# A change to a kernel

A Trainium2 kernel in Tile. Each change is traced through the code before it is run; then its result is given, and at the end why.

## The inputs

From the reference program:

~~~python
D_MODEL = 1024
BATCH = 1
SEQ = 2048
DEPTH = 1
CHUNK = 64
D_MIX = D_MODEL
D_SSM = D_MIX // 2
D_ATT = D_MIX - D_SSM
SSM_GROUP = 16
N_SSM_GROUPS = D_SSM // SSM_GROUP
SSM_STATE = 64
HEAD_DIM = 64
N_HEADS = D_ATT // HEAD_DIM
LEFT_CHUNKS = 8
BAND = (LEFT_CHUNKS + 1) * CHUNK
MAX_REL = 128
D_FF = -(-8 * D_MODEL // (3 * 256)) * 256
D_IN = D_SSM + 3 * D_ATT
EPS = 1e-6
DT_MIN = 1e-3
DT_MAX = 1e-1
kernel_name = "hymba_s5_chunked_attention_block"
_drawn_inputs = setup_inputs
def setup_inputs(seed: int = 0) -> dict:
    key = jax.random.key(seed)
    ks = jax.random.split(key, 24)
    f32 = jnp.float32
    L, G, P, H = DEPTH, N_SSM_GROUPS, SSM_STATE, SSM_GROUP
    def nrm(k, shape, scale):
        return jax.random.normal(k, shape, f32) * scale
    def gain(k, n):
        return 1.0 + 0.05 * jax.random.normal(k, (L, n), f32)
    lam_re = -0.5 + 0.01 * jax.random.normal(ks[3], (L, G, P), f32)
    lam_im = math.pi * jnp.arange(P, dtype=f32)[None, None, :] + 0.01 * jax.random.normal(ks[4], (L, G, P), f32)
    log_dt = jax.random.uniform(ks[5], (L, G), f32, math.log(DT_MIN), math.log(DT_MAX))
    return {
        "x": jax.random.normal(ks[0], (BATCH, SEQ, D_MODEL), f32),
        "norm_mix_g": gain(ks[1], D_MODEL),
        "w_in": nrm(ks[2], (L, D_MODEL, D_IN), D_MODEL ** -0.5),
        "ssm_lam_re": lam_re,
        "ssm_lam_im": lam_im,
        "ssm_log_dt": log_dt,
        "ssm_b_re": nrm(ks[6], (L, G, P, H), (2.0 * H) ** -0.5),
        "ssm_b_im": nrm(ks[7], (L, G, P, H), (2.0 * H) ** -0.5),
        "ssm_c_re": nrm(ks[8], (L, G, H, P), (2.0 * P) ** -0.5),
        "ssm_c_im": nrm(ks[9], (L, G, H, P), (2.0 * P) ** -0.5),
        "ssm_d": nrm(ks[10], (L, G, H), 1.0),
        "ssm_w_glu": nrm(ks[11], (L, D_SSM, D_SSM), D_SSM ** -0.5),
        "ssm_b_glu": nrm(ks[12], (L, D_SSM), 0.02),
        "attn_rel_bias": nrm(ks[13], (L, N_HEADS, 2 * MAX_REL + 1), 0.5),
        "norm_ssm_out_g": gain(ks[14], D_SSM),
        "norm_att_out_g": gain(ks[15], D_ATT),
        "w_out": nrm(ks[16], (L, D_MIX, D_MODEL), D_MIX ** -0.5),
        "norm_ffn_g": gain(ks[17], D_MODEL),
        "w_gate": nrm(ks[18], (L, D_MODEL, D_FF), D_MODEL ** -0.5),
        "w_up": nrm(ks[19], (L, D_MODEL, D_FF), D_MODEL ** -0.5),
        "w_down": nrm(ks[20], (L, D_FF, D_MODEL), D_FF ** -0.5),
        "norm_final_g": 1.0 + 0.05 * jax.random.normal(ks[21], (D_MODEL,), f32),
    }
def setup_inputs(seed=0):
    import zlib
    import numpy as np
    out = dict(_drawn_inputs(seed))
    spreads = {}
    factors = {'ssm_lam_re': 200.0,
     'ssm_b_glu': 8.0,
     'ssm_lam_im': 35.184,
     'ssm_log_dt': 40.232,
     'ssm_b_re': 49.168,
     'ssm_b_im': 49.328,
     'ssm_c_re': 49.432,
     'ssm_c_im': 49.312}
    for name, (base, spread) in spreads.items():
        noise = np.random.default_rng([zlib.crc32(name.encode()), seed]).standard_normal(out[name].shape)
        drawn = base * np.exp(spread * noise) if base else spread * noise
        out[name] = __import__('jax').numpy.asarray(drawn.astype(out[name].dtype))
    for name, factor in factors.items():
        out[name] = (out[name] * factor).astype(out[name].dtype)
    return out
~~~

## The kernel

This version passes the check below. Parts that the changes do not touch are left out, as marked.

~~~python
import math
from contextlib import ExitStack
from itertools import chain, cycle, islice
import concourse.bass as bass
import concourse.tile as tile
from concourse import mybir
from concourse.masks import make_identity
F32 = mybir.dt.float32
F32R = mybir.dt.float32r
I32 = mybir.dt.int32
AF = mybir.ActivationFunctionType
ALU = mybir.AluOpType
AX = mybir.AxisListType
P = 128
SEQ, D = 2048, 1024
KT = D // P
DS = 512
NG, CH, NS = 32, 16, 64
NPR = NG // 2
L = 8
NC = SEQ // L
GB, GP = 4, 2
H, HD = 8, 64
SB = 512
NSB = SEQ // SB
FF = 2816
NF = FF // P
HALF = 1024
EPS = 1e-6
LAG = 2
WB = 3
OPEN, GSTART = 119, 122
R1 = 13
SGB = 2
ON_POOL = 2, 5, 7
RA1, RA2 = 2, 12
QS = 4, 5, 6, 7, 0, 1, 2, 3
HTA = -12, -9
HTS = -8, -6
HTP = 2
LIGHT = 0.8
SL = 1
LPH = 2
V0 = 0, 4
DB, XB = 3, 2
SW = 15
CUT = -8, -2, 2, 7, 13, 19, 24
CUTL = -8, -2, 2, 7, 13, 19, 23
ORDER = "sptf"
PINA = True
YL = 8
YX = 9
X1B = 6
TAIL = (0, 512), (512, 256), (768, 256)
MAGIC = 12582912.0
F2 = NF // 2
SB_, CB_, GB_ = 5, 5, 10
DG = 3
DGROUPS = (3, 3, 3, 2), (3, 3, 3)
LATER = 230
TAILF = 9, 10, 20, 21
class Ordered:
    def __init__(self, tc):
        self.tc = tc
    def matmul(self, *a, **b):
        return self.tc.keep_in_program_order(self.tc.nc.tensor.matmul(*a, **b))
    def transpose(self, *a, **b):
        return self.tc.keep_in_program_order(self.tc.nc.tensor.transpose(*a, **b))
class Pinned:
    def __init__(self, tc, eng):
        self.tc, self.eng = tc, eng
    def __getattr__(self, name):
        f = getattr(self.eng, name)
        return lambda *a, **b: self.tc.keep_in_program_order(f(*a, **b))
class K:
    def __init__(self, tc, io):
        self.tc, self.nc, self.io = tc, tc.nc, io
        self.n = 0
        self.te = Ordered(tc)
        self.ta = self.te if PINA else tc.nc.tensor
        self.V, self.A, self.Q = (Pinned(tc, e) for e in (tc.nc.vector, tc.nc.scalar, tc.nc.sync))
    def pk(self):
        return self.tc.alloc_tile_pool(name="pk", bufs=1, side="right", reuse_waits="tile")
    def t(self, pool, tag, shape, dt=F32, **kw):
        self.n += 1
        return pool.tile(list(shape), dt, tag=tag, name=f"{tag}_{self.n}", **kw)
def f32(ap):
    return ap.bitcast(F32)
def newton(k, pool, ps, n, w, V=None):
    V = V or k.nc.vector
    v, f, y, o = (k.t(pool, t, [P, w], bufs=2) for t in ("nv", "nf", "ny", "no"))
    V.tensor_scalar(v[:], ps, 1.0 / n, EPS, op0=ALU.mult, op1=ALU.add)
    V.tensor_copy(f[:], v[:].bitcast(I32))
    V.tensor_scalar(f[:], f[:], -0.5, 1597463007.0, op0=ALU.mult, op1=ALU.add)
    V.tensor_copy(y[:].bitcast(I32), f[:])
    V.tensor_scalar(v[:], v[:], -0.5, None, op0=ALU.mult)
    for a, b in ((y, o), (o, y), (y, o)):
        V.tensor_tensor(f[:], a[:], a[:], op=ALU.mult)
        V.tensor_tensor(f[:], f[:], v[:], op=ALU.mult)
        V.scalar_tensor_tensor(b[:], f[:], 1.5, a[:], op0=ALU.add, op1=ALU.mult)
    return o
def tok_sums(k, te, ps, c, sq):
    for i in range(4):
        te.matmul(ps[:, c + i : c + i + 1], sq[:, i * P : (i + 1) * P], k.ones[:], start=True, stop=True)
def spread(k, te, pb, o, c):
    for i in range(4):
        te.transpose(pb[:, i * P : (i + 1) * P], o[:, c + i : c + i + 1].to_broadcast([P, P]), k.ident[:])
def rstd_steps(k, te, psum, pool, tag, sq, n, out, **kw):
    nt = out.shape[-1] // P
    ps = k.t(psum, *tag, **kw)
    sqs = sq if isinstance(sq, list) else [sq]
    for i in range(nt):
        for m, sq in enumerate(sqs):
            te.matmul(ps[:, i : i + 1], sq[:, i * P : (i + 1) * P], k.ones[:], start=m == 0, stop=m == len(sqs) - 1)
    with k.tc.high_priority():
        o = newton(k, pool, ps[:, :nt], n, nt)
    yield
    pb = k.t(psum, *tag, **kw)
    for i in range(nt):
        te.transpose(pb[:, i * P : (i + 1) * P], o[:, i : i + 1].to_broadcast([P, P]), k.ident[:])
    k.nc.scalar.copy(out, pb[:, : nt * P])
    yield
def mm3(te, out, whi, wlo, xhi, xlo, first, last, **kw):
    te.matmul(out, whi, xhi, start=first, stop=False, **kw)
    te.matmul(out, whi, xlo, start=False, stop=False, **kw)
    te.matmul(out, wlo, xhi, start=False, stop=last, **kw)
def split(k, hi, lo, raw, lo_eng=None, hi_eng=None):
    nc = k.nc
    (hi_eng or nc.scalar).copy(hi, raw)
    (lo_eng or nc.gpsimd).tensor_tensor(lo, raw, f32(hi), op=ALU.subtract)
def ssm_prologue(k, ident, S):
    tc, nc, io = k.tc, k.nc, k.io
    V = nc.vector
    with tc.tile_pool(name="pro", bufs=1) as p:
# ... lines 135 to 148 left out
        def sm(dt=F32):
            cnt[0] += 1
            return k.t(p, f"s{cnt[0]}", [P, NPR], dt)
        def ts(in0, s1, s2=None, op0=ALU.mult, op1=ALU.add):
            o = sm()
            if s2 is None:
                V.tensor_scalar(o[:], in0[:], s1, None, op0=op0)
            else:
                V.tensor_scalar(o[:], in0[:], s1, s2, op0=op0, op1=op1)
            return o
        def tt(a, b, op):
            o = sm()
            V.tensor_tensor(o[:], a[:], b[:], op=op)
            return o
        def stt(a, s, b, op0, op1):
            o = sm()
            V.scalar_tensor_tensor(o[:], a[:], s, b[:], op0=op0, op1=op1)
            return o
        def rnd(a, s):
            m = ts(a, s, MAGIC, ALU.mult, ALU.add)
            return ts(m, MAGIC, None, ALU.subtract)
        def poly(r, cs):
            o = ts(r, cs[0], cs[1])
            for c in cs[2:]:
                o = tt(o, r, ALU.mult)
                o = ts(o, c, None, ALU.add)
            return o
        def pow2(kk):
            f = ts(kk, 127.0, 8388608.0, ALU.add, ALU.mult)
            i = sm(I32)
            V.tensor_copy(i[:], f[:])
            return i
# ... lines 181 to 225 left out
        V.reciprocal(rden[:], den[:])
        a1 = ts(ar, 1.0, None, ALU.subtract)
        fr = tt(tt(tt(a1, lr, ALU.mult), tt(ai, li, ALU.mult), ALU.add), rden, ALU.mult)
        fi = tt(tt(tt(ai, lr, ALU.mult), tt(a1, li, ALU.mult), ALU.subtract), rden, ALU.mult)
        def cmul(our, oui, xr, xi, yr, yi, shape, neg=False, eng=V, tag="cm"):
            n = math.prod(shape)
            w = 576 if eng is V else 64
            ops = (ALU.add, ALU.subtract) if neg else (ALU.subtract, ALU.add)
            def v(m):
                a = k.t(p, tag + m, [P, w])[:, :n]
                if len(shape) == 3:
                    return a.rearrange("p (a b c) -> p a b c", a=shape[0], b=shape[1])
                return a.rearrange("p (a b) -> p a b", a=shape[0])
# ... lines 239 to 243 left out
        def transposes(pk, b_, wt):
            bst = k.t(pk, "bst", [P, 8, 2, NS], bufs=2)
            for q in range(4):
                ps = k.t(k.pro_psum, "pp", [P, 512])[:].rearrange("p (a b) -> p a b", a=4)
                for c in range(2):
                    k.te.transpose(ps[:, c, :], wt[c][:, q].rearrange("p j c -> p (j c)"), ident[:])
                nc.scalar.copy(bst[:, 2 * q : 2 * q + 2].rearrange("p g c n -> p c g n"), ps[:, :2].rearrange("p c (g n) -> p c g n", g=2))
                if q % 2:
                    yield
            nc.gpsimd.dma_start(S["bst"][b_], bst[:].rearrange("p g c n -> p (g c n)"))
        bbr, bbi = k.t(p, "bbr", [P, NPR, CH]), k.t(p, "bbi", [P, NPR, CH])
        def bc(a, n):
            return a.unsqueeze(2).to_broadcast([P, NPR, n])
# ... lines 257 to 261 left out
        V.tensor_copy(pi[:, :, 1:2], ai[:].unsqueeze(2))
        def extend(tr, ti, base, n, **kw):
            def b(a):
                return a[:, :, base : base + 1].to_broadcast([P, NPR, n])
            o = 1 if tr.shape[2] == 9 else 0
            cmul(tr[:, :, base + 1 : base + 1 + n], ti[:, :, base + 1 : base + 1 + n],
                 tr[:, :, o : o + n], ti[:, :, o : o + n], b(tr), b(ti), [NPR, n], **kw)
        extend(pr, pi, 1, 1)
        extend(pr, pi, 2, 2)
        extend(pr, pi, 4, 4)
        def pc(a, qs, n):
            return a[:, qs, :n].unsqueeze(3).to_broadcast([P, 4, n, CH])
        def rc(a, qs):
            return a[:, qs, L - 1 :: -1].unsqueeze(3).to_broadcast([P, 4, L, CH])
        def cc(a, qs, n):
            return a[:, qs].unsqueeze(2).to_broadcast([P, 4, n, CH])
# ... lines 278 to 280 left out
        yield
        def products(out, n, xr, xi, yr, yi, neg):
            ops = (ALU.add, ALU.subtract) if neg else (ALU.subtract, ALU.add)
            t1, t2 = (k.t(p, m, [P, 576])[:, : 64 * n].rearrange("p (a b c) -> p a b c", a=4, b=n) for m in ("cm1", "cm2"))
            for o, op, y1, y2 in ((out[0], ops[0], yr, yi), (out[1], ops[1], yi, yr)):
                k.V.tensor_tensor(t1, xr, y1, op=ALU.mult)
                yield
                k.V.tensor_tensor(t2, xi, y2, op=ALU.mult)
                yield
                k.V.tensor_tensor(o, t1, t2, op=op)
                yield
        def pair(n):
            ts = [k.t(p, f"vw{i}", [P, 576], bufs=4)[:, : 64 * n] for i in range(2)]
            return ts, [t.rearrange("p (a b c) -> p a b c", a=4, b=n) for t in ts]
        for b_ in range(4):
            qs = slice(4 * b_, 4 * b_ + 4)
            _, vt = pair(9)
            yield from products(vt, 9, pc(pr, qs, 9), pc(pi, qs, 9), cc(cr, qs, 9), cc(ci, qs, 9), True)
            for g2 in range(2):
                for c in range(2):
# ... lines 301 to 303 left out
        for b_ in range(4):
            qs = slice(4 * b_, 4 * b_ + 4)
            _, wt = pair(L)
            yield from products(wt, L, rc(pr, qs), rc(pi, qs), cc(bbr, qs, L), cc(bbi, qs, L), False)
            wts.append(wt)
        a8 = S["a8"]
        G, kw = nc.gpsimd, dict(eng=nc.gpsimd, tag="cp")
        G.tensor_copy(a8[:, 0, :, 0:1], pr[:, :, 8:9])
        G.tensor_copy(a8[:, 1, :, 0:1], pi[:, :, 8:9])
        for b_ in (0, 1, 3):
            extend(a8[:, 0], a8[:, 1], b_, b_ + 1, **kw)
        G.tensor_copy(a8[:, :, :, 8:9], a8[:, :, :, 7:8])
        for b_ in (0, 1, 3):
            extend(a8[:, 0, :, 8:], a8[:, 1, :, 8:], b_, b_ + 1, **kw)
        for n, e in enumerate((0, 7, 15)):
            G.tensor_scalar(S["sw"][:, n, 0, :], a8[:, 1, :, e], -1.0, None, op0=ALU.mult)
# ... lines 320 to 331 left out
        for b_ in range(4):
            vgs.append(k.t(pk, "vg", [P, 8, P], bufs=4))
            nc.sync.dma_start(vgs[b_][:], S["v"].rearrange("q g c n m -> (c n) (q g) m")[:, 8 * b_ : 8 * b_ + 8, :P])
        yield
# ... lines 336 to 350 left out
RING = "hi0x", "lo0x", "hi1x", "lo1x", "hi2x", "lo2x", "xt", "xt"
def u_phase(k, ident, S, aw, front):
    tc, nc, io = k.tc, k.nc, k.io
    with ExitStack() as cx:
        po = cx.enter_context(tc.tile_pool(name="uo", side="right", bufs=1, reuse_waits="tile"))
        p1 = cx.enter_context(tc.tile_pool(name="u1", side="right", bufs=1, reuse_waits="tile"))
        psum = cx.enter_context(tc.tile_pool(name="ups", bufs=6, space=bass.MemoryType.PSUM, reuse_waits="tile"))
        psum2 = cx.enter_context(tc.tile_pool(name="ups2", bufs=2, space=bass.MemoryType.PSUM, reuse_waits="tile"))
        k.pro_psum = psum2
        wh, wl = k.t(p1, "wuh", [P, KT, DS], F32R), k.t(p1, "wul", [P, KT, DS], F32R)
        rsn = S["rsn"][:].rearrange("p (c j) -> p j c", j=L)
        te, V, A, Q = k.te, k.V, k.A, k.Q
        X, ST, pbs = {}, {}, {}
        def ring(q):
            return k.t(aw, RING[q], [P, SB], bufs=2 if q > 5 else 1)
        def pair(b, q):
            pool, x = (po, "o") if b % 2 else (aw, "")
            return tuple(k.t(pool, f"{n}{q}{x}", [P, 512], F32R) for n in ("hi", "lo"))
        def load(b):
            xts = [ring(q) for q in range(KT)]
            for q, xt in enumerate(xts):
                Q.dma_start(xt[:], io["xp"][q * P : (q + 1) * P, 2 * b : 2 * b + 2, :].rearrange("p j c -> p (j c)"))
            return xts
        def operands(b, xts, work=0, each=None):
            X[b] = []
            for q, xt in enumerate(xts):
                hi, lo = pair(b, q)
                A.copy(hi[:], xt[:])
                V.tensor_tensor(lo[:], xt[:], f32(hi[:]), op=ALU.subtract)
                X[b].append((hi, lo))
                do(work)
                if each:
                    each(q)
# ... lines 384 to 399 left out
        def squares(b):
            ST[b] = ss = k.t(p1, "ss", [P, 4], bufs=4)
            for i in range(2):
                xn = k.t(aw, "w", [P, 2, D], bufs=WB)
                Q.dma_start(xn[:], io["x"].rearrange("(h p j) d -> j h p d", p=P, j=L)[2 * b + i].rearrange("h p d -> p h d"))
                for h in range(2):
                    A.activation(xn[:, h], xn[:, h], AF.Square, accum_out=ss[:, 2 * i + h : 2 * i + h + 1])
        def mm(b, f, ps, q):
            fs = slice(f * P, (f + 1) * P)
            mm3(te, ps[:], wh[:, q, fs], wl[:, q, fs], X[b][q][0][:], X[b][q][1][:], q == 0, q == KT - 1)
        def sums(b):
            ST[b] = newton(k, p1, ST[b][:], D, 4, V)
        def spread_(b):
            ps = k.t(psum2, "pp", [P, 512])
            spread(k, te, ps, ST[b], 0)
            pbs[b] = pb = k.t(p1, "pb", [P, 512], bufs=3)
            A.copy(pb[:], ps[:])
            A.copy(rsn[:, 2 * b : 2 * b + 2, :], pb[:].rearrange("p (j c) -> p j c", j=2))
        def evac(b, f, ps):
            us = k.t(p1, "us", [P, 2, NC], bufs=4)
            V.tensor_tensor(us[:], ps[:].rearrange("p (j c) -> p j c", j=2), pbs[b][:].rearrange("p (j c) -> p j c", j=2), op=ALU.mult)
            nc.gpsimd.dma_start(S["u"][f * P : (f + 1) * P, 2 * b : 2 * b + 2, :], us[:])
        def group(b, f, roots=None):
            ps = k.t(psum, "ps", [P, 512])
            for q in range(KT):
                if q == 4 and roots is not None:
                    spread_(roots)
                mm(b, f, ps, q)
            return ps
        def evacs(b, pss):
            for f in range(4):
                evac(b, f, pss[f])
        pss = [k.t(psum, "ps", [P, 512]) for _ in range(4)]
        pro = ssm_prologue(k, ident, S)
        def do(n):
            for _ in range(n):
                next(pro)
# ... lines 437 to 449 left out
        held = now + [group(1, 2), group(1, 3)]
# ... lines 451 to 458 left out
        held = now + [group(2, 2), group(2, 3, 2)]
# ... lines 460 to 468 left out
def ssm_unit(k, p, psum, S, b, eng):
    nc = k.nc
    F = GB * CH
    U = k.t(p, "U", [P, GB, NC])
    def load(out, in_):
        ins = nc.sync.dma_start(out, in_)
        if b == 0:
            k.tc.keep_in_program_order(ins)
# ... lines 477 to 488 left out
    X = k.t(p, "X", [P, 2, GP, NC])
    for q in range(GP):
        ps = k.t(psum, "pj", [P, 2, NC], bufs=2)
# ... lines 492 to 501 left out
    def step(dst, src, e, n):
        ar = a8[:, 0, qs, (0, 7, 15)[e]].unsqueeze(1).to_broadcast([P, 2, GP]).unsqueeze(3).to_broadcast([P, 2, GP, n])
        aw = S["sw"][:, e, :, qs].unsqueeze(3).to_broadcast([P, 2, GP, n])
        t = k.t(p, "st1", [P, 2, GP, NC // 8])
        t2 = k.t(p, "st2", [P, 2, GP, NC // 8])
        eng.tensor_tensor(t[:, :, :, :n], src, ar, op=ALU.mult)
        eng.tensor_tensor(t2[:, :, :, :n], src[:, ::-1], aw, op=ALU.mult)
        eng.tensor_tensor(dst, dst, t[:, :, :, :n], op=ALU.add)
        eng.tensor_tensor(dst, dst, t2[:, :, :, :n], op=ALU.add)
    def carry(dst, end, i0, n):
        for c in range(2):
            for e in range(2):
                t = k.t(p, "fx", [P, GP, NC // 8, 7])[:, :, :n]
                pw = a8[:, c if e == 0 else 1 - c, qs, i0 : i0 + 7].unsqueeze(2).to_broadcast([P, GP, n, 7])
                eng.tensor_tensor(t, end[:, e].unsqueeze(3).to_broadcast([P, GP, n, 7]), pw, op=ALU.mult)
                eng.tensor_tensor(dst[:, c], dst[:, c], t, op=ALU.subtract if e == 1 and c == 0 else ALU.add)
            yield
# ... lines 519 to 532 left out
    XG = k.XG
# ... lines 534 to 539 left out
    Y = k.t(p, "X", [P, GB, NC])
    for q in range(GP):
        ps = k.t(psum, "pj", [P, 2, NC], bufs=2)
# ... lines 543 to 551 left out
SSM_N = YL + GP + 7 + 7 + 3 + 4  + YX + GP
class Unit:
    def __init__(self, gen, n, s0, s1, pre=0, done=0, light=1):
        self.gen, self.n, self.s0, self.s1, self.pre, self.done = gen, n, s0, s1, pre, done
        self.room = lambda a, b: sum(light if s % 4 == LPH else 1 for s in range(a, b))
    def advance(self, s):
        if s < self.s0 - self.pre:
            return
        want = 1
        if s >= self.s0:
            want += math.ceil((self.n - 1) * self.room(self.s0, s + 1) / self.room(self.s0, self.s1) - 1e-9)
        if s >= self.s1 - 1:
            want = self.n + 1
        while self.done < want:
            self.done += 1
            if next(self.gen, self) is self:
                self.done = 1 << 30
def att_phase(k, ident, S):
    tc, nc, io = k.tc, k.nc, k.io
    with ExitStack() as cx:
        aw = tc.alloc_tile_pool(name="aw", reuse_waits="tile", bufs=1, side="right")
        hT, vts, qk, keep = {}, {}, {}, {}
        def load_w(sb, n):
            w = k.t(aw, "w", [P, 2, 1024], F32R, bufs=WB)
            if sb == 0:
                raw = k.t(aw, "raw", [P, 1024], bufs=2)
                pin = n in (0, 4)
                (k.Q if pin else nc.sync).dma_start(raw[:], io["w_qk"][n] if n < 8 else io["w_v"][n - 8])
                split(k, w[:, 0], w[:, 1], raw[:], k.V if pin else k.wlo_eng, k.A if pin else None)
                keep[n] = w
            else:
                nc.sync.dma_start(f32(w[:]), S["ws"][n])
            return w[:, 0], w[:, 1]
        def keep_w(n):
            if n in keep:
                (k.Q if n in (0, 4) else nc.sync).dma_start(S["ws"][n], f32(keep.pop(n)[:]))
        def hT_unit(sb, q0=0, q1=KT):
# ... lines 589 to 591 left out
            V, A, Q = (k.V, k.A, k.Q) if sb == 0 else (nc.vector, nc.scalar, nc.sync)
            def load(q):
                if q < q1:
                    x = RING[q] if sb == 0 and q < 2 * DB else None
                    xts[q] = k.t(aw, x, [P, SB]) if x else k.t(aw, "xt", [P, SB], bufs=XB)
                    Q.dma_start(xts[q][:], io["xt"][q * P : (q + 1) * P, ts])
# ... lines 598 to 600 left out
            def low(q):
                V.tensor_tensor(lo[q][:], xts[q][:], f32(hi[q][:]), op=ALU.subtract)
# ... lines 603 to 658 left out
        QK_N = 1 + 2 * KT
# ... lines 660 to 684 left out
        V_N = 1 + 4 * 4
# ... lines 686 to 688 left out
        def load_nb(h):
            nb = k.t(aa, "nb", [P, 640], bufs=2)
            nc.sync.dma_start(nb[:], S["nbm"][h])
            return nb
# ... lines 693 to 760 left out
        def pv_scale(st):
            sb, pr, _, _ = st
            ya, rb = yas[sb, pr], rbs.pop((sb, pr))
            pb = k.t(psum, "pj", [P, 512], bufs=2)
            for i in range(4):
                k.ta.transpose(pb[:, i * P : (i + 1) * P], rb[:, i].rearrange("p h d -> p (h d)"), ident[:])
            nc.vector.tensor_tensor(ya[:], ya[:], pb[:], op=ALU.mult)
            nc.sync.dma_start(S["ya"][sb, pr * P : (pr + 1) * P, :], ya[:])
        st_head, yas, sums, rbs = {}, {}, {}, {}
        steps = [(sb, pr, hh, qp) for sb in range(NSB) for pr in range(4) for hh in range(2) for qp in range(4)]
        first = qk_unit(0, 0)
        def table():
            corner = k.t(aw, "corner", [64, 64])
            nc.gpsimd.memset(corner[:], 1e30)
            k.Q.dma_start(S["nbm"][:], bass.AP(S["nb"].tensor, S["nb"].offset + 1, [[768, H], [1, P], [1, 640]]))
            for m in range(2):
                k.Q.dma_start(S["nbm"][:, m * 64 : m * 64 + 64, m * 576 : m * 576 + 64].rearrange("h p c -> p h c"), corner[:].unsqueeze(1).to_broadcast([64, H, 64]))
        def operands():
            for _ in hT_unit(0):
                pass
            table()
        pro = u_phase(k, ident, S, aw, (lambda: next(first), operands))
        pfs = cx.enter_context(tc.tile_pool(name="apf", bufs=2, space=bass.MemoryType.PSUM, reuse_waits="tile"))
        pps = k.pro_psum = tc.alloc_tile_pool(name="apro", bufs=6, space=bass.MemoryType.PSUM, reuse_waits="tile")
# ... lines 785 to 791 left out
        pv = cx.enter_context(tc.tile_pool(name="av", reuse_waits="tile", bufs=8))
        aa = cx.enter_context(tc.tile_pool(name="aa", reuse_waits="tile", bufs=1))
        sp = tc.alloc_tile_pool(name="ssm", reuse_waits="tile", bufs=1)
        psum = cx.enter_context(tc.tile_pool(name="aps", bufs=1, space=bass.MemoryType.PSUM, reuse_waits="tile"))
        psum2 = cx.enter_context(tc.tile_pool(name="aps2", bufs=1, space=bass.MemoryType.PSUM, reuse_waits="tile"))
        units = []
        for sb in range(NSB):
            g0 = sb * 32
            C = CUT if sb < NSB - 1 else CUTL
# ... lines 801 to 810 left out
        N = len(steps)
# ... lines 812 to 831 left out
PY, PZ = 8, 1
MIX_N = 17 + PY + PZ
def mix_phase(k, S, bank):
    tc, nc, io = k.tc, k.nc, k.io
    te = k.te
    with ExitStack() as cx:
        rx = ExitStack()
        my = rx.enter_context(tc.tile_pool(name="my", reuse_waits="tile", bufs=1, side="right"))
        mz = rx.enter_context(tc.tile_pool(name="mz", reuse_waits="tile", bufs=1, side="right"))
# ... lines 841 to 844 left out
        BIG = ("big", [P, 1024])
        W, Wg = {}, {}
        def load_wg():
            for q in range(4):
                wgh, wgl = Wg[q] = k.t(my, f"wgh{q}", [P, DS], F32R), k.t(my, f"wgl{q}", [P, DS], F32R)
                raw = k.t(mz, "sg", [P, DS], bufs=SGB)
                nc.sync.dma_start(raw[:], io["w_glu"][q * P : (q + 1) * P, :])
                split(k, wgh[:], wgl[:], raw[:], nc.vector)
        def load_wo(n, pool, tag, **kw):
            raw = k.t(pool, tag, [P, 1024], **kw)
            nc.sync.dma_start(raw[:], io["w_out"][QS[n] * P : (QS[n] + 1) * P, :])
            return raw
        def split_wo(raws):
            for n, q in enumerate(QS):
                W[q] = k.t(mx, f"woh{q}", [P, D], F32R), k.t(mx, f"wol{q}", [P, D], F32R)
                raw = raws[n] if n < len(raws) else load_wo(n, wr, "xt")
                split(k, W[q][0][:], W[q][1][:], raw[:], nc.vector if n % 2 else nc.gpsimd)
        def squares(src):
            sq = k.t(mz, "sq", [P, SB], bufs=2)
            for f in range(4):
                if f == 0:
                    nc.scalar.activation(sq[:], src[f], AF.Square)
                else:
                    t = k.t(mz, "sg", [P, SB], bufs=SGB)
                    nc.scalar.activation(t[:], src[f], AF.Square)
                    (nc.gpsimd if f == 2 else nc.vector).tensor_tensor(sq[:], sq[:], t[:], op=ALU.add)
            return sq
# ... lines 872 to 892 left out
        def load_a(b, sb):
            b.ya = [k.t(mw, f"ya{f}", [P, SB])[:] for f in range(4)]
            for f in range(4):
                nc.sync.dma_start(b.ya[f], S["ya"][sb, f * P : (f + 1) * P])
            b.sqa = squares(b.ya)
        def glu(b, bank, late=False):
            def by8(a):
                return a.rearrange("p (a b) -> p a b", a=L)
# ... lines 901 to 919 left out
        def rstd1(b, c, ps):
            tok_sums(k, te, ps, 0, b.sqs if c else b.sqa)
            with tc.high_priority():
                b.o[c] = newton(k, mz, ps[:, :4], DS, 4)
        def rstd2(b, c, pb):
            for f, (y, g) in enumerate(zip((b.ya, b.ys)[c], (ga, gs)[c : c + 1] * 4)):
                nc.vector.scalar_tensor_tensor(y, y, g[:, f : f + 1], pb, op0=ALU.mult, op1=ALU.mult)
        def big():
            return k.t(psum, *BIG)
        def norm(b, n):
            ps = big()
            pcs = [ps[:, 512 * c : 512 * c + 512] for c in range(2)]
            if n:
                for c in range(2):
                    spread(k, te, pcs[c], b.o[c], 0)
            for c in range(2):
                (rstd2 if n else rstd1)(b, c, pcs[c])
        def mixed(b, c):
            for n, (q, y) in enumerate(zip(QS[4 * c : 4 * c + 4], (b.ya, b.ys)[c])):
                mt = k.t(mx, f"m{q}", [P, 2, SB], F32R)
                mh, ml = b.m[q] = mt[:, 0], mt[:, 1]
                split(k, mh, ml, y, nc.gpsimd if n % 2 else nc.vector)
# ... lines 942 to 966 left out
        def next_block(sb):
            b = load(sb)
            load_a(b, sb)
            for _ in glu(b, big):
                pass
            return b
        def pre_tiles():
            while True:
                for f in range(4):
                    for m in "hl":
                        yield k.t(my, f"g{m}{f}", [P, SB])
                t = k.t(my, "yr", [P, 4, L, 128])[:].rearrange("p a b c -> p (a b c)")
                for i in range(8):
                    yield t[:, i * SB : (i + 1) * SB]
        load_wg()
        yield
        mw = rx.enter_context(tc.tile_pool(name="mw", reuse_waits="tile", bufs=2, side="right"))
        wr = rx.enter_context(tc.tile_pool(name="wr", reuse_waits="tile", bufs=2, side="right"))
# ... lines 985 to 1000 left out
        def bk():
            nonlocal psum
            psum = k.psum
            return bank() if psum is None else big()
# ... lines 1005 to 1008 left out
        psum, mx = k.psum, k.mx
# ... lines 1010 to 1015 left out
        for sb in range(NSB):
# ... lines 1017 to 1030 left out
            for n in range(4):
# ... lines 1032 to 1038 left out
                if n in (0, 1) and xr:
                    next(xr)
                if n in (1, 2) and sb + 1 < NSB:
                    norm(nxt, n - 1)
                for _ in range(PRE0.get((sb, n), 0)):
                    next(pre)
                if (sb, n) == (NSB - 1, 1):
                    rx.close()
                    k.ga1 = tc.alloc_tile_pool(name="ga1", reuse_waits="tile", bufs=1, side="right")
                    k.gr = tc.alloc_tile_pool(name="gr", reuse_waits="tile", bufs=2, side="right")
                    wr = cx.enter_context(tc.tile_pool(name="wr2", reuse_waits="tile", bufs=2, side="right"))
                    k.hT = build(k, S, 0, k.ga1, EARLY)
            if sb < NSB - 1:
                xr = rstd_steps(k, te, psum, k.mf, BIG, b.sa[:], D, S["rsn"][:, sb * SB : (sb + 1) * SB])
            if sb == 1:
                pre = pre_steps(k, S, 0, pre_tiles().__next__, True)
            k.last = b.sa[:]
            b = nxt
B11, B21, T2, T1, T3, B22, T4 = range(7)
EARLY, LATE = (B11, T1, T2, B21, T3), (B22, T4)
PRE0 = {(2, 1): 1, (2, 2): 1, (2, 3): 1, (3, 0): 2, (3, 1): 1}
def in_turn(n, load, first, second):
    for q in range(n + 1):
        if q:
            second(q - 1)
        if q < n:
            load(q)
            yield
            first(q)
        yield
def weight_steps(k, S, tile, tile1):
    nc = k.nc
    V = nc.vector
    st = {}
    def put(f, n, a):
        nc.sync.dma_start(S["wc"][f, n], a[:])
    def load(f):
        st[f] = []
        for r, c in ((0, 0), (0, 1), (F2, 0), (F2, 1)):
            a = tile()
            nc.sync.dma_start(a[:], k.io["w_down"][(f + r) * P : (f + r + 1) * P, c * 512 : (c + 1) * 512])
            st[f].append(a)
    def first(f):
        a11, a21, a12, a22 = st[f]
        for n, a in ((B11, a11), (B21, a12), (T4, a22)):
            put(f, n, a)
        s1 = tile1()
        V.tensor_tensor(s1[:], a21[:], a22[:], op=ALU.add)
        put(f, T1, s1)
        V.tensor_tensor(a21[:], a11[:], a21[:], op=ALU.subtract)
        put(f, T3, a21)
        st[f].append(s1)
    def second(f):
        a11, _, a12, _, s1 = st.pop(f)
        V.tensor_tensor(a11[:], s1[:], a11[:], op=ALU.subtract)
        put(f, T2, a11)
        V.tensor_tensor(a12[:], a12[:], a11[:], op=ALU.subtract)
        put(f, B22, a12)
    for m, f in enumerate(TAILF):
        k.Q.dma_start(S["wt"][m], k.io["w_down"][f * P : (f + 1) * P, :])
    yield from in_turn(F2, load, first, second)
def pre_steps(k, S, hf, tile, deep, tile1=None):
    nc = k.nc
    V = nc.vector
    t0 = hf * HALF
    st = {}
    def put(q, n, b):
        nc.sync.dma_start(S["hc"][hf, n, :, q], b)
    def load(q):
        st[q] = []
        for r, c in ((0, 0), (0, 1), (4, 0), (4, 1)):
            b = tile()[:]
            ts = slice(t0 + c * 512, t0 + c * 512 + 512)
            nc.sync.dma_start(b, S["x1"][(q + r) * P : (q + r + 1) * P, ts])
            st[q].append((b, q + r, ts))
    def first(q):
        for b, r, ts in st[q]:
            V.scalar_tensor_tensor(b, b, k.gf[:, r : r + 1], S["rsn"][:, ts], op0=ALU.mult, op1=ALU.mult)
        b11, b12, b21, b22 = st[q] = [b for b, _, _ in st[q]]
        for n, b in ((B11, b11), (B21, b21), (B22, b22)):
            put(q, n, b)
        t = (tile1 or tile)()[:]
        V.tensor_tensor(t, b12, b11, op=ALU.subtract)
        put(q, T1, t)
        V.tensor_tensor(b12, b22, b12, op=ALU.subtract)
        put(q, T3, b12)
        st[q].append(t)
    def second(q):
        b11, b12, b21, b22, t = st.pop(q)
        V.tensor_tensor(b22, b22, t, op=ALU.subtract)
        put(q, T2, b22)
        V.tensor_tensor(b21, b21, b22, op=ALU.subtract)
        put(q, T4, b21)
# ... lines 1132 to 1137 left out
    else:
        yield from in_turn(4, load, first, second)
def build(k, S, hf, pool, ns):
    hT = {}
    for n in ns:
        hi, lo = hT[n] = tuple(k.t(pool, f"{m}{n}", [P, 4, 512], F32R) for m in ("hi", "lo"))
        with k.tc.high_priority():
            for q in range(4) if hf == 0 else (slice(0, 4),):
                k.nc.sync.dma_start(f32(lo[:, q]), S["hc"][hf, n, :, q])
        for q in range(4):
            split(k, hi[:, q], lo[:, q], f32(lo[:, q]), k.nc.gpsimd if q % 2 else k.nc.vector)
    return hT
def gate_up_phase(k, S):
    tc, nc, io = k.tc, k.nc, k.io
    V, te = nc.vector, k.te
    with ExitStack() as cx:
        ga = cx.enter_context(tc.tile_pool(name="ga", reuse_waits="tile", bufs=1, side="right"))
        gp = cx.enter_context(tc.tile_pool(name="gp", reuse_waits="tile", bufs=4))
        g2 = cx.enter_context(tc.tile_pool(name="g2", reuse_waits="tile", bufs=2))
        gb = cx.enter_context(tc.tile_pool(name="gb", reuse_waits="tile", bufs=1))
        psum = {n: cx.enter_context(tc.tile_pool(name=f"gps{n}", bufs=b, space=bass.MemoryType.PSUM, reuse_waits="tile")) for n, b in (("W", 2), ("X", 3), ("Y", 3))}
        def bank(n):
            return k.t(psum[n], n, [P, 512])
        xr = rstd_steps(k, te, psum["X"], k.mf, ("X", [P, 512]), k.last, D, S["rsn"][:, (NSB - 1) * SB :])
        raws = cycle((k.gr,) * 2 + (g2,) * 2)
        class Proj:
# ... lines 1164 to 1169 left out
                def s(x, y, op):
                    o = k.t(gb, "S", [P, 512], bufs=SB_)
                    V.tensor_tensor(o[:], x, y, op=op)
                    return o[:]
# ... lines 1174 to 1177 left out
            def product(self, n, raw, ps, first):
                c = k.t(gb, "c", [P, 2, 512], F32R, bufs=CB_)
                split(k, c[:, 0], c[:, 1], raw)
                hi, lo = self.hT[n]
                for q in range(4):
                    cs = slice(q * P, (q + 1) * P)
                    mm3(te, ps[:], c[:, 0, cs], c[:, 1, cs], hi[:, q], lo[:, q], first and q == 0, q == 3, skip_group_check=True)
            def keep(self, ps):
                u = k.t(gb, "u", [P, 512], bufs=4)
                nc.scalar.copy(u[:], ps[:])
                return u
            def add(self, u, ps, r, c):
                V.tensor_tensor(u[:], u[:], ps[:], op=ALU.add)
                self.post(u, r, c)
            def one(self):
                self.x, self.y = bank("X"), bank("Y")
                self.product(B11, self.a11, self.x, True)
                self.u1 = self.keep(self.x)
                self.product(T1, self.s1, self.y, True)
            def two(self):
                w = bank("W")
                self.product(T2, self.s2, self.x, False)
                self.u2 = self.keep(self.x)
                self.product(B21, self.a12, w, True)
                self.add(self.u1, w, 0, 0)
                self.product(T3, self.s3, self.x, False)
                u3 = self.keep(self.x)
                self.add(u3, self.y, 1, 1)
            def three(self):
                self.product(B22, self.s4, self.y, False)
                self.add(self.u2, self.y, 0, 1)
                self.product(T4, self.a22, self.x, False)
                self.post(self.x, 1, 0)
        before = None
        tiles = (lambda: k.t(gp, "px", [P, 512])), (lambda: k.t(gb, "S", [P, 512], bufs=SB_))
        pre = chain(pre_steps(k, S, 1, tiles[0], False, tiles[1]), weight_steps(k, S, *tiles))
        for hf in range(2):
            hT = build(k, S, 1, k.ga1, EARLY) if hf else k.hT
            hT.update(build(k, S, hf, ga, LATE))
            for f in range(F2):
                gs = {}
                def gt():
                    return k.t(gb, "g", [P, 512], bufs=GB_)
                def gate(u, r, c, gs=gs):
                    g = gs[r, c] = gt()
                    nc.scalar.activation(g[:], u[:], AF.Silu)
                def up(u, r, c, gs=gs, hf=hf, f=f):
                    g = gs[r, c]
                    V.tensor_tensor(g[:], g[:], u[:], op=ALU.mult)
                    if hf and f + r * F2 in TAILF:
                        nc.sync.dma_start(S["h"][TAILF.index(f + r * F2), :, c * 512 : (c + 1) * 512], g[:])
                        return
                    def put(n, b):
                        nc.sync.dma_start(S["hq"][hf, f, n], b[:])
                    if (r, c) == (0, 0):
                        put(B11, g)
                    elif (r, c) == (1, 1):
                        put(B22, g)
                    elif (r, c) == (0, 1):
                        t1, t2 = gt(), gt()
                        V.tensor_tensor(t1[:], g[:], gs[0, 0][:], op=ALU.subtract)
                        put(T1, t1)
                        V.tensor_tensor(t2[:], gs[1, 1][:], t1[:], op=ALU.subtract)
                        put(T2, t2)
# ... lines 1242 to 1249 left out
                for w, post in (("w_gate", gate), ("w_up", up)):
# ... lines 1251 to 1255 left out
                    before = p
                    if hf or f > 1:
                        next(pre, None)
                if hf == 0 and f < 2:
                    next(xr)
        before.three()
    k.gr.release()
    k.ga1.release()
def down_phase(k, S):
    tc, nc, io = k.tc, k.nc, k.io
    V, te = nc.vector, k.te
    with ExitStack() as cx:
        fa = cx.enter_context(tc.tile_pool(name="fa", reuse_waits="tile", bufs=1))
        a0, r1, r2, a1 = (cx.enter_context(tc.tile_pool(name=n, reuse_waits="tile", bufs=b, side="right")) for n, b in (("a0", 1), ("r1", 4), ("r2", 6), ("a1", 1)))
        ring = cycle((r1,) * 4 + (r2,) * 6)
        dx, dy = (cx.enter_context(tc.tile_pool(name=n, bufs=4, space=bass.MemoryType.PSUM, reuse_waits="tile")) for n in ("dx", "dy"))
        def bank(pool):
            return k.t(pool, "ps", [P, 512])
        def operand(src, lo_eng, early=False):
            g, n = src.shape[0], src.shape[2]
            t = k.t(next(ring), "hd", [P, 2 * DG * 512], F32R)
            hi, lo = (t[:, m * g * n : (m + 1) * g * n].rearrange("p (g c) -> p g c", g=g) for m in range(2))
            with tc.high_priority() if early else ExitStack():
                nc.sync.dma_start(f32(lo), src.rearrange("g p c -> p g c"))
            split(k, hi, lo, f32(lo), lo_eng)
            return hi, lo
        def group(hf, f0, g, acc, early):
            fs = slice(f0, f0 + g)
            x, y = [bank(dx) for _ in range(4)], None
            for n, on_x, first, r, c in ((B11, 1, 1, 0, 0), (T1, 0, 1, 1, 1), (T2, 1, 0, 0, 1), (B22, 0, 0, 0, 1), (T3, 1, 0, 1, 1), (B21, 0, 1, 0, 0), (T4, 1, 0, 1, 0)):
                h = operand(S["hq"][hf, fs, n], V, early and n in (B11, T1))
                w = operand(S["wc"][fs, n], None, early and n in (B11, T1))
                if n == B11 and f0 == 0:
                    load_acc(hf, acc)
                if not on_x and first:
                    y = [bank(dy) for _ in range(4)]
                for i, ps in enumerate(x if on_x else y):
                    for f in range(g):
                        ic = slice(i * P, (i + 1) * P)
                        mm3(te, ps[:], w[0][:, f, ic], w[1][:, f, ic], h[0][:, f], h[1][:, f], first == 1 and f == 0, f == g - 1, skip_group_check=True)
                    a = acc[i + 4 * r][:, c * 512 : (c + 1) * 512]
                    V.tensor_tensor(a, a, ps[:], op=ALU.add)
        def load_acc(hf, acc):
            for i in range(KT):
                a = k.t((a0, a1)[hf], f"acc{i}", [P, HALF])
                nc.sync.dma_start(a[:], S["x1"][i * P : (i + 1) * P, hf * HALF : (hf + 1) * HALF])
                acc.append(a)
        def down(hs, ds, tiles, acc, t0, tn, end):
            pss = [bank(dy if tiles[0] else dx) for _ in tiles]
            ts = slice(t0, t0 + tn)
            for n, ((hh, hl), (dh, dl)) in enumerate(zip(hs, ds)):
                for i, ps in zip(tiles, pss):
                    ic = slice(i * P, (i + 1) * P)
                    mm3(te, ps[:, :tn], dh[:, 0, ic], dl[:, 0, ic], hh[:, 0, ts], hl[:, 0, ts], n == 0, n == len(hs) - 1)
            for i, ps in zip(tiles, pss):
                V.tensor_tensor(acc[i][:, ts], acc[i][:, ts], ps[:, :tn], op=ALU.add)
                end.square(i)
        class End:
            def __init__(self, hf, acc, t0, tn):
                self.acc, self.n, self.ts, self.out = acc, tn, slice(t0, t0 + tn), slice(hf * HALF + t0, hf * HALF + t0 + tn)
                self.sa = []
            def square(self, i):
                n, m = self.n, (i + 1) % 2 if self.n <= 256 and i > 1 else 0
                if i == 0 or i == 1 and n <= 256:
                    self.sa.append(k.t(fa, "sb", [P, 256]) if i else k.t(k.mf, "sa", [P, 512], bufs=2))
                    nc.scalar.activation(self.sa[i][:, :n], self.acc[i][:, self.ts], AF.Square)
                else:
                    t = k.t(fa, "sg", [P, 512], bufs=2)
                    nc.scalar.activation(t[:, :n], self.acc[i][:, self.ts], AF.Square)
                    (nc.gpsimd if m else nc.vector).tensor_tensor(self.sa[m][:, :n], self.sa[m][:, :n], t[:, :n], op=ALU.add)
            def sums(self):
                self.rs = k.t(fa, "rs", [P, 512])
                self.r = rstd_steps(k, k.te, dy, fa, ("ps", [P, 512]), self.sa, D, self.rs[:, : self.n])
                next(self.r)
                for i in ON_POOL:
                    v = self.acc[i][:, self.ts]
                    nc.scalar.activation(v, v, AF.Copy, scale=k.go[:, i : i + 1])
            def products(self):
                next(self.r)
                for i, a in enumerate(self.acc):
                    v = a[:, self.ts]
                    if i in ON_POOL:
                        nc.gpsimd.tensor_tensor(v, v, self.rs[:, : self.n], op=ALU.mult)
                    else:
                        nc.vector.scalar_tensor_tensor(v, v, k.go[:, i : i + 1], self.rs[:, : self.n], op0=ALU.mult, op1=ALU.mult)
                    nc.sync.dma_start(io["out"][i * P : (i + 1) * P, self.out], a[:, self.ts])
        ends = []
        for hf in range(2):
            acc = []
            f0 = 0
            for n, g in enumerate(DGROUPS[hf]):
                group(hf, f0, g, acc, (hf, n) == (0, 0))
                f0 += g
                if n in (0, 1):
                    for e in ends:
                        (e.sums, e.products)[n]()
            if hf == 0:
                ends = [End(hf, acc, t, 512) for t in (0, 512)]
                for e in ends:
                    for i in range(KT):
                        e.square(i)
        hs, ds = zip(*((operand(S["h"][m : m + 1], V), operand(S["wt"][m : m + 1], None)) for m in range(4)))
        last = None
        for t0, tn in TAIL:
            if t0 == 512:
                last.sums()
            e = End(1, acc, t0, tn)
            for i in (0, 4):
                down(hs, ds, range(i, i + 4), acc, t0, tn, e)
                if t0 > 512 and i == 0:
                    last.sums()
                if t0 > 512 and i == 4 or t0 == 512 and i == 0:
                    last.products()
            last = e
        last.sums()
        last.products()
def block_kernel(tc, io, phases="pusamf"):
    nc = tc.nc
    k = K(tc, io)
    k.ssm_eng, k.wlo_eng = nc.gpsimd, nc.vector
    with ExitStack() as cx:
        dram = cx.enter_context(tc.tile_pool(name="dram", bufs=1, space=bass.MemoryType.DRAM))
        cp = cx.enter_context(tc.tile_pool(name="const", bufs=1))
        k.t(cx.enter_context(tc.tile_pool(name="edge", bufs=1, side="right")), "edge", [P, 56])
        def pp():
            return tc.tile_pool(name="psum", bufs=4, space=bass.MemoryType.PSUM, reuse_waits="tile")
        S = {
            "u": k.t(dram, "u", [DS, L, NC]), "y": k.t(dram, "y", [DS, L, NC]),
            "ya": k.t(dram, "ya_s", [NSB, DS, SB]), "x1": k.t(dram, "x1", [D, SEQ]),
            "k": k.t(dram, "ks", [2, H, P, SB]), "nbm": k.t(dram, "nbms", [H, P, 640]), "nb": k.t(dram, "nbs", [H, 768]),
            "bst": k.t(dram, "bsts", [4, P, 8 * P]), "v": k.t(dram, "vs", [NPR, 2, 2, NS, 9 * CH]),
            "hc": k.t(dram, "hc", [2, 7, P, 4, 512]), "h": k.t(dram, "hs", [4, P, HALF]), "ws": k.t(dram, "wss", [12, P, 2, 1024]),
            "hq": k.t(dram, "hq", [2, F2, 7, P, 512]), "wc": k.t(dram, "wc", [F2, 7, P, 512]), "wt": k.t(dram, "wt", [4, P, HALF]),
            "bb": k.t(dram, "bbs", [NPR, 2, 2, NS, CH]), "kt": k.t(dram, "kts", [CH, NG, 2, P]),
        }
        k.psum = None
        k.names = {n: a.tensor.name for n, a in S.items()}
        ident = k.t(cp, "ident", [P, P])
# ... lines 1394 to 1396 left out
        nc.vector.memset(k.ones[:], 1.0)
        k.gm, k.gf, k.go = (k.t(cp, n, [P, KT]) for n in ("g_mix", "g_ffn", "g_final"))
        for n, g in (("g_mix", k.gm), ("g_ffn", k.gf), ("g_final", k.go)):
            nc.sync.dma_start(g[:], io[n])
        S["rsn"] = k.t(cp, "rsn", [P, SEQ])
        with tc.tile_pool(name="nbp", bufs=1) as p:
# ... lines 1403 to 1406 left out
        with tc.tile_pool(name="powers", bufs=1) as p:
# ... lines 1408 to 1410 left out
        with tc.tile_pool(name="mf", reuse_waits="tile", bufs=1) as mf:
            with pp() as psum, tc.tile_pool(name="mx", reuse_waits="tile", bufs=1) as mx:
                k.psum, k.mf, k.mx = psum, mf, mx
                for _ in mix:
                    pass
# ... lines 1416 to 1421 left out
    def pairs(v):
        return np.ascontiguousarray(v.reshape(NPR, 2, NS, -1).transpose(1, 2, 0, 3).reshape(P, NPR, -1))
    def cols(v):
        return np.ascontiguousarray(v.reshape(-1, P).T)
    def blocks(v, r, c):
        v = v.reshape(v.shape[0] // r, r // P, P, -1, c).transpose(0, 3, 2, 1, 4)
        return v.reshape(-1, P, r // P * c)
# ... lines 1429 to 1442 left out
def kernel(**inputs):
# ... lines 1444 to 1448 left out
    for name, a in layout(inputs).items():
        arrays[f"in_{name}"] = a
        io[name] = nc.dram_tensor(f"in_{name}", a.shape, mybir.dt.from_np(a.dtype), kind="ExternalInput").ap()
    io["out"] = nc.dram_tensor("out", (D, SEQ), F32, kind="ExternalOutput").ap()
# ... lines 1453 to 1457 left out
~~~

## The check

Each version is built for the chip and then run in the instruction-level simulator with its race detector on. The run must end, and the outputs must be finite and agree with the reference within bounds. A version can fail by a data race, a semaphore race, a deadlock, NaN or inf, wrong values, a read of memory that it has not written, or a refusal by the build. The simulator fills memory that was never written with NaN and refuses most reads of bytes that still belong to an earlier tile. Tile gives a tile its slot at its first write; tiles of one tag take their slots in the order in which the code first writes them, while other ready work may be reordered; a deadlock over slots is found when the kernel is built.

## Change 1, to the kernel above

~~~diff
--- before.py
+++ after.py
@@ -105,7 +105,7 @@
 def spread(k, te, pb, o, c):
     for i in range(4):
         te.transpose(pb[:, i * P : (i + 1) * P], o[:, c + i : c + i + 1].to_broadcast([P, P]), k.ident[:])
-def rstd_steps(k, te, psum, pool, tag, sq, n, out, **kw):
+def rstd_steps(k, te, psum, pool, tag, sq, n, out, then=None, **kw):
     nt = out.shape[-1] // P
     ps = k.t(psum, *tag, **kw)
     sqs = sq if isinstance(sq, list) else [sq]
@@ -115,7 +115,7 @@
     with k.tc.high_priority():
         o = newton(k, pool, ps[:, :nt], n, nt)
     yield
-    pb = k.t(psum, *tag, **kw)
+    pb = k.t(then or psum, *tag, **kw)
     for i in range(nt):
         te.transpose(pb[:, i * P : (i + 1) * P], o[:, i : i + 1].to_broadcast([P, P]), k.ident[:])
     k.nc.scalar.copy(out, pb[:, : nt * P])
@@ -1282,11 +1282,13 @@
         def group(hf, f0, g, acc, early):
             fs = slice(f0, f0 + g)
             x, y = [bank(dx) for _ in range(4)], None
+            loaded = []
             for n, on_x, first, r, c in ((B11, 1, 1, 0, 0), (T1, 0, 1, 1, 1), (T2, 1, 0, 0, 1), (B22, 0, 0, 0, 1), (T3, 1, 0, 1, 1), (B21, 0, 1, 0, 0), (T4, 1, 0, 1, 0)):
                 h = operand(S["hq"][hf, fs, n], V, early and n in (B11, T1))
-                w = operand(S["wc"][fs, n], None, early and n in (B11, T1))
-                if n == B11 and f0 == 0:
-                    load_acc(hf, acc)
+                w = operand(S["wc"][fs, n], V if early else None, early and n in (B11, T1))
+                if f0 == 0 and n != B22 and (r, c) not in loaded:
+                    loaded.append((r, c))
+                    load_acc(hf, acc, r, c)
                 if not on_x and first:
                     y = [bank(dy) for _ in range(4)]
                 for i, ps in enumerate(x if on_x else y):
@@ -1295,15 +1297,17 @@
                         mm3(te, ps[:], w[0][:, f, ic], w[1][:, f, ic], h[0][:, f], h[1][:, f], first == 1 and f == 0, f == g - 1, skip_group_check=True)
                     a = acc[i + 4 * r][:, c * 512 : (c + 1) * 512]
                     V.tensor_tensor(a, a, ps[:], op=ALU.add)
-        def load_acc(hf, acc):
-            for i in range(KT):
-                a = k.t((a0, a1)[hf], f"acc{i}", [P, HALF])
-                nc.sync.dma_start(a[:], S["x1"][i * P : (i + 1) * P, hf * HALF : (hf + 1) * HALF])
-                acc.append(a)
-        def down(hs, ds, tiles, acc, t0, tn, end):
+        def load_acc(hf, acc, r, c):
+            if not acc:
+                acc += [k.t((a0, a1)[hf], f"acc{i}", [P, HALF]) for i in range(KT)]
+            for i in range(4 * r, 4 * r + 4):
+                nc.sync.dma_start(acc[i][:, c * 512 : (c + 1) * 512], S["x1"][i * P : (i + 1) * P, hf * HALF + c * 512 : hf * HALF + (c + 1) * 512])
+        def down(hs, ds, tiles, acc, t0, tn, end, mid=None):
             pss = [bank(dy if tiles[0] else dx) for _ in tiles]
             ts = slice(t0, t0 + tn)
             for n, ((hh, hl), (dh, dl)) in enumerate(zip(hs, ds)):
+                if n == 2 and mid:
+                    mid()
                 for i, ps in zip(tiles, pss):
                     ic = slice(i * P, (i + 1) * P)
                     mm3(te, ps[:, :tn], dh[:, 0, ic], dl[:, 0, ic], hh[:, 0, ts], hl[:, 0, ts], n == 0, n == len(hs) - 1)
@@ -1325,7 +1329,7 @@
                     (nc.gpsimd if m else nc.vector).tensor_tensor(self.sa[m][:, :n], self.sa[m][:, :n], t[:, :n], op=ALU.add)
             def sums(self):
                 self.rs = k.t(fa, "rs", [P, 512])
-                self.r = rstd_steps(k, k.te, dy, fa, ("ps", [P, 512]), self.sa, D, self.rs[:, : self.n])
+                self.r = rstd_steps(k, k.te, dy, fa, ("ps", [P, 512]), self.sa, D, self.rs[:, : self.n], dx)
                 next(self.r)
                 for i in ON_POOL:
                     v = self.acc[i][:, self.ts]
@@ -1357,15 +1361,11 @@
         hs, ds = zip(*((operand(S["h"][m : m + 1], V), operand(S["wt"][m : m + 1], None)) for m in range(4)))
         last = None
         for t0, tn in TAIL:
-            if t0 == 512:
-                last.sums()
             e = End(1, acc, t0, tn)
             for i in (0, 4):
-                down(hs, ds, range(i, i + 4), acc, t0, tn, e)
-                if t0 > 512 and i == 0:
+                down(hs, ds, range(i, i + 4), acc, t0, tn, e, last and i and last.products)
+                if last and i == 0:
                     last.sums()
-                if t0 > 512 and i == 4 or t0 == 512 and i == 0:
-                    last.products()
             last = e
         last.sums()
         last.products()
~~~

### Trace

1. The diff, hunk by hunk.
 - `rstd_steps` gains `then=None` before `**kw`, and `pb` comes from `then or psum`.
 - `group`: adds the list `loaded`; the `wc` operand's low part goes to `V` when `early`; `load_acc` is called per quarter (r, c).
 - `load_acc`: creates eight `acc{i}` tiles at once in a0 or a1, then loads 4 tiles x 512 columns per call.
 - `down`: gains `mid`, called before the n == 2 matmuls.
 - `End.sums`: passes `dx` as `then`, so `ps` uses dy and `pb` uses dx, both with tag "ps".
 - Tail loop: `sums` of the previous piece moves after the i == 0 `down`; `products` moves into the i == 4 `down`.

2. Callers of `rstd_steps`. The mix and gate/up calls pass eight positional arguments, ending with the slice of `S["rsn"]`; `then` stays None there and `then or psum` gives their own pool. In `End.sums` the ninth positional is `dx`. The tag `("ps", [P, 512])` is the one `bank` uses, so the shape and the 2 KiB bank match. A pool object in `then or psum` has to be truthy; a pool is an ordinary object in every printed use.

3. Is each quarter of `acc` loaded before it is added to? The tuple order at f0 = 0 is as follows.
 - B11 (0,0): loads acc 0..3, columns 0:512.
 - T1 (1,1): loads acc 4..7, columns 512:1024.
 - T2 (0,1): loads acc 0..3, columns 512:1024.
 - B22 (0,1): skipped, and already loaded by T2.
 - T3 (1,1) and B21 (0,0): already in `loaded`.
 - T4 (1,0): loads acc 4..7, columns 0:512.

 The consumer is `a = acc[i + 4 * r][:, c * 512 : (c + 1) * 512]`, with the same r and c as the load earlier in that iteration. All four quarters arrive, each before its first add.

4. Indices of the new DMA. The source is `S["x1"][i * P : (i + 1) * P, hf * HALF + c * 512 : hf * HALF + (c + 1) * 512]`; at hf = 1, c = 1 that is columns 1536:2048 of 2048. Both sides are [128, 512] float32. The tiles exist from the first call, and `acc +=` extends the caller's list in place, so `acc` in `down_phase` holds eight entries. Later groups have f0 = 3, 6 or 9 and load nothing.

5. Could a quarter still to be loaded overwrite sums? At T4 the DMA writes acc[4..7][:, 0:512], while the T1 and T3 adds touched only columns 512:1024 of those tiles. The ranges are disjoint, and the only write before the T4 add to the T4 columns is the DMA. The squares of hf = 0 and the whole-tile readers come after all groups.

6. The `wc` low part on VectorE. `split` runs `tensor_tensor(lo, raw, f32(hi), op=subtract)`; both inputs are SBUF views of one tile starting at partition 0, the form the `hq` operand already uses with `V`. The Trainium skill's warning about two Vector inputs starting in different quadrants does not bite. `nc.vector` here is not a `Pinned` engine, so these splits may be reordered around adds; a split waits only for its own DMA and the ScalarE copy.

7. dx banks for the hf = 0 ends, now used during hf = 1. After group 0, both `sums` run, each taking one dy bank for `ps` after the B21 banks. After group 1, both `products` take a dx bank for `pb`. At that point the four x banks of group 1 are last read by the T4 adds, already in the code. Each `pb` takes a slot once one such add is done and returns it after `scalar.copy(out, pb...)`. Group 2's `x` tiles are requested and written afterwards. No bank is held across the wait.

8. Tail, t0 = 0: `last` is None, so `mid` is None. Tiles 0..3 use dx, 4..7 use dy, and `if last and i == 0` does not fire. Then `last = e0`.

9. Tail, t0 = 512, i = 0: `last and i and last.products` gives 0, so there is no `mid`. Four dx banks are used. Then `e0.sums()` takes one dy bank, whose predecessors are the four released by the e0 adds. e0's squares 0..7 were all emitted at t0 = 0, so `sa` is complete by dependency.

10. Tail, t0 = 512, i = 4: four dy banks are wanted while `ps` holds one. Could this lock? The fourth accumulator waits for `ps`, read only by newton's first VectorE operation, which needs only the four column sums already earlier on TensorE. It frees without any later matmul.

11. The middle call. Accumulators of tiles 4..7 are open in all four dy banks when `mid` runs at n == 2; they close at n == 3. The transposes are `Ordered`, so they sit on TensorE between n = 1 and n = 2. If `pb` wanted a dy bank, TensorE would wait for adds that need n = 3. It is taken from `dx`, whose four tiles 0..3 finished at n = 3 of the previous `down` and are freed by the adds `acc[i][:, ts] + ps`. These adds do not depend on the transposes, so the suspected cycle is absent.

12. Do the transposes disturb the open sums? The Trainium skill, on PSUM, limits the clearing of has-written bits to the bank written, on the quadrants written. `pb` is in a dx bank, the sums are in dy banks. The accumulation of n = 2, 3 continues intact.

13. Tail, t0 = 768: down i = 0 reuses dx, where `pb` of e0 was freed by its copy. `square(1)` asks for `sb` with one slot while e1's `sb` is unread until `e1.sums`. Is that a cycle? `e1.sums` matmuls need e1's squares and earlier TensorE work only; the e2 matmuls of tiles 0..3 do not need e2's `sb`. `square(1)` waits, TensorE goes on, the slot is released. `e2` needs a third tail `sa` with two slots: e0's was released by its sums during t0 = 512. At i = 4 `mid` is `e1.products`, the same shape as step 11.

14. `rs` has one slot. e0's is first written at the middle of t0 = 512, i = 4 and read by its products; e1's is first written in the middle of t0 = 768, i = 4; e2's after the loop. Newton's output `no` has two slots, and one is live at a time in the tail, two for the pair of hf = 0 ends. For e1 and e2, `out` is `self.rs[:, :256]`, so nt = 2 and two transposes fill exactly what is copied.

15. Coverage and ordering of outputs. e0 covers 0:512, e1 512:768, e2 768:1024; each gets `sums` then `products` once, e2's after the loop. `products` scales acc columns of the previous piece only, disjoint from those the running `down` adds to. The ScalarE scaling of `ON_POOL` tiles in `sums` follows the squares of the same columns by overlap dependencies.

16. Weighing. No step gave a fault. The riskiest new access is `pb` taken in the middle of four open accumulators; `self.rs[:, : self.n], dx)` closes it, since its bank's former owners are done and freed by adds that wait on nothing later. What remains is an unseen line or a builder detail about quarter-written tiles. The forecast is that the version passes.

Verdict before the run: it passes the check (chance of passing: 90 in 100).

### Result

The version passed the check.

## Why change 1 passed

A near version deadlocked:

~~~text
DeadlockException: Deadlock detected!
Tile ps_3598_20106 (needed by I-20107, InstMatmult from kernel.py::68) is waiting for a slot of tag 'ps' of pool 'dy' (bufs=4); all of that tag's slots are held by ps_3594_20078, ps_3595_20079, ps_3596_20080, ps_3597_20081.
If the tiles on a line above must be live at the same time, raise bufs= for their tag or give some of them another tag.
  line 1453, in kernel: with tile.TileContext(nc) as tc:
~~~

From that version to this one:

~~~diff
--- before.py
+++ after.py
@@ -106,5 +106,5 @@
     for i in range(4):
         te.transpose(pb[:, i * P : (i + 1) * P], o[:, c + i : c + i + 1].to_broadcast([P, P]), k.ident[:])
-def rstd_steps(k, te, psum, pool, tag, sq, n, out, **kw):
+def rstd_steps(k, te, psum, pool, tag, sq, n, out, then=None, **kw):
     nt = out.shape[-1] // P
     ps = k.t(psum, *tag, **kw)
@@ -116,5 +116,5 @@
         o = newton(k, pool, ps[:, :nt], n, nt)
     yield
-    pb = k.t(psum, *tag, **kw)
+    pb = k.t(then or psum, *tag, **kw)
     for i in range(nt):
         te.transpose(pb[:, i * P : (i + 1) * P], o[:, i : i + 1].to_broadcast([P, P]), k.ident[:])
@@ -1330,5 +1330,5 @@
             def sums(self):
                 self.rs = k.t(fa, "rs", [P, 512])
-                self.r = rstd_steps(k, k.te, dy, fa, ("ps", [P, 512]), self.sa, D, self.rs[:, : self.n])
+                self.r = rstd_steps(k, k.te, dy, fa, ("ps", [P, 512]), self.sa, D, self.rs[:, : self.n], dx)
                 next(self.r)
                 for i in ON_POOL:
~~~

The place most likely to break is `mid()`, called in `down` at `if n == 2 and mid:`. At t0 = 512 and 768 with i = 4, `pss = [bank(dy if tiles[0] else dx) for _ in tiles]` names four dy tiles, and by n == 2 their first matmuls have taken all four dy banks. Their sums close only at n == 3, and the adds that free them come after. `last.products` emits transposes into `pb`, and `Ordered` keeps TensorE in program order, so those transposes precede the n == 2 and n == 3 matmuls.

The near version took `pb` from dy. Its message says that `ps_3598_20106`, needed by I-20107 (InstMatmult), waits for tag 'ps' of pool 'dy' (bufs=4), all held by ps_3594 to ps_3597. Five consecutive names fit four accumulators followed by `pb`. `sums` would draw `rs` before its `ps`. Line 68 of the kernel is the `transpose` of `Ordered`, and the only dy tile that a transpose writes in the near version is `pb`. So the pair is `pb` against the open accumulators; whether at 512 or 768 the message does not say.

The differing lines, `then=None`, `then or psum` and the argument `dx`, move `pb` to dx. The dx banks belonged to tiles 0..3, whose sums are complete and whose adds wait on no transpose. The deciding rule is from the message: a tile waits while every slot of its tag is held. The near version gives no program; the pass says nothing about a chip.

The trace in hindsight. The forecast was right. Step 11 decided it: it found four open dy accumulators at n == 2, stated that a dy `pb` would make TensorE wait for adds that need n = 3, and closed the question with dx. The near run bears out that cycle. Step 2 assumed that a pool object is truthy in `then or psum`; the builder's code is not printed, and the pass supports it, since a falsy dx would have fallen back to dy, the arrangement that deadlocked. The result also settles, for the checker, the doubts about quarter loads of `acc` in steps 3 to 5, the single `sb` slot in step 13 and the single `rs` slot in step 14.

To carry over. When work that takes a PSUM tile is moved between the matmuls of an open accumulation on an in-order TensorE, count the slots of the pool it draws from at that point. Check that one can be freed without any matmul still to come.
